# A change to a kernel

A Trainium2 kernel in raw Bass. Each change is traced through the code before it is run; then its result is given, and at the end why.

## The inputs

From the reference program:

~~~python
D_MODEL = 1024
BATCH = 1
SEQ = 1024
DEPTH = 1
N_META = 16
RWKV_HEADS = 8
HEAD_SIZE = 64
RWKV_WIDTH = RWKV_HEADS * HEAD_SIZE
CONV_GROUPS = 8
CONV_WIDTH = D_MODEL // 2
CONV_K = 3
DECAY_LORA = 64
AAA_LORA = 64
GATE_LORA = 128
N_EXPERTS = 32
TOP_K = 4
D_FF = D_MODEL
SWIGLU_ALPHA = 1.702
SWIGLU_LIMIT = 7.0
MOE_BLOCK = 128
NORM_EPS = 1e-5
LNX_EPS = 64e-5
IN_COLS = 3 * RWKV_WIDTH + 3 * CONV_WIDTH + 2 * D_MODEL
kernel_name = "hybrid_rwkv7_shortconv_moe_block"
_drawn_inputs = setup_inputs
def setup_inputs(seed: int = 0) -> dict:
    key = jax.random.key(seed)
    ks = iter(jax.random.split(key, 48))
    f32 = jnp.float32
    R, C, D = RWKV_WIDTH, CONV_WIDTH, D_MODEL
    def nrm(shape, scale):
        return scale * jax.random.normal(next(ks), shape, f32)
    def uni(shape):
        return jax.random.uniform(next(ks), shape, f32, 0.2, 0.8)
    n = jnp.arange(R, dtype=f32) / (R - 1)
    w0_base = (-6.5 + 5.0 * n ** 0.85)[None, :]
    return {
        "x": nrm((BATCH, SEQ, D), 1.0),
        "meta_tokens": nrm((N_META, D), 1.0),
        "ln1_g": 1.0 + nrm((DEPTH, D), 0.01),
        "w_in": nrm((DEPTH, D, IN_COLS), D ** -0.5),
        "mu_r": uni((DEPTH, R)),
        "mu_k": uni((DEPTH, R)),
        "mu_v": uni((DEPTH, R)),
        "mu_w": uni((DEPTH, D)),
        "mu_a": uni((DEPTH, D)),
        "mu_g": uni((DEPTH, D)),
        "w0": w0_base + nrm((DEPTH, R), 0.1),
        "w_w1": nrm((DEPTH, D, DECAY_LORA), D ** -0.5),
        "w_w2": nrm((DEPTH, DECAY_LORA, R), 0.1 * DECAY_LORA ** -0.5),
        "a0": nrm((DEPTH, R), 0.1),
        "w_a1": nrm((DEPTH, D, AAA_LORA), D ** -0.5),
        "w_a2": nrm((DEPTH, AAA_LORA, R), AAA_LORA ** -0.5),
        "w_g1": nrm((DEPTH, D, GATE_LORA), D ** -0.5),
        "w_g2": nrm((DEPTH, GATE_LORA, R), GATE_LORA ** -0.5),
        "k_k": 0.85 + nrm((DEPTH, R), 0.05),
        "k_a": 1.0 + nrm((DEPTH, R), 0.05),
        "r_k": nrm((DEPTH, R), 0.1),
        "lnx_g": 1.0 + nrm((DEPTH, R), 0.01),
        "lnx_b": nrm((DEPTH, R), 0.01),
        "w_o_rwkv": nrm((DEPTH, R, D), R ** -0.5),
        "conv_w": nrm((DEPTH, CONV_K, C), CONV_K ** -0.5),
        "w_o_conv": nrm((DEPTH, C, D), C ** -0.5),
        "w_o": nrm((DEPTH, D, D), D ** -0.5),
        "ln2_g": 1.0 + nrm((DEPTH, D), 0.01),
        "w_router": nrm((DEPTH, D, N_EXPERTS), D ** -0.5),
        "b_router": nrm((DEPTH, N_EXPERTS), 0.01),
        "w_e_gate": nrm((DEPTH, N_EXPERTS, D, D_FF), D ** -0.5),
        "b_e_gate": nrm((DEPTH, N_EXPERTS, D_FF), 0.01),
        "w_e_up": nrm((DEPTH, N_EXPERTS, D, D_FF), D ** -0.5),
        "b_e_up": nrm((DEPTH, N_EXPERTS, D_FF), 0.01),
        "w_e_down": nrm((DEPTH, N_EXPERTS, D_FF, D), D_FF ** -0.5),
        "b_e_down": nrm((DEPTH, N_EXPERTS, D), 0.01),
        "lnf_g": 1.0 + nrm((D,), 0.01),
    }
def setup_inputs(seed=0):
    import zlib
    import numpy as np
    out = dict(_drawn_inputs(seed))
    spreads = {}
    factors = {'mu_w': 8.0,
     'w_w1': 6.143,
     'w_w2': 4.264,
     'lnx_g': 13.944,
     'lnx_b': 13.353,
     'b_e_gate': 23.103,
     'b_e_up': 29.151,
     'b_e_down': 53.166,
     'lnf_g': 154.469,
     'ln2_g': 3.18,
     'b_router': 2.936}
    for name, (base, spread) in spreads.items():
        noise = np.random.default_rng([zlib.crc32(name.encode()), seed]).standard_normal(out[name].shape)
        drawn = base * np.exp(spread * noise) if base else spread * noise
        out[name] = jnp.asarray(drawn.astype(out[name].dtype))
    for name, factor in factors.items():
        out[name] = (out[name] * factor).astype(out[name].dtype)
    return out
~~~

## The kernel

This version passes the check below. Parts that the changes do not touch are left out, as marked.

~~~python
from contextlib import ExitStack
import concourse.bass as bass
from concourse import mybir
class Plan:
    def __init__(self, nc, at):
        self.nc, self.at = nc, at
    def __call__(self, name, shape, dt=mybir.dt.float32):
        size = 4
        for n in shape[1:]:
            size *= n
        t = self.nc.alloc_sbuf_tensor_at(name, shape, dt, offset=self.at)
        self.at += (size + 31) // 32 * 32
        return t[(slice(None),) * len(shape)]
def mixing_program(nc, ctx, a, bank, keep, shared):
# ... lines 15 to 20 left out
    D = 1024
    META = 16
    TOK = 1040
    NT = 10
    TP = TOK // NT
    KT = D // 128
    RW = 512
    NJ = RW // 128
    HS = 64
    NCH = 4
    CH = TOK // NCH
    NU = 2 * NT
    NB = NU // 4
# ... lines 34 to 37 left out
    def sem(name):
        return ctx.enter_context(nc.semaphore(name))
    ident, eps_t, h_all, zero_out, wo_add = shared['ident'], shared['eps_t'], shared['h_all'], shared['zero_out'], shared['wo_add']
    epsx_t = keep("epsx_t", [128, 1])
    dz = keep("dz", [128, 8])
# ... lines 43 to 45 left out
    AT = wk("AT", [TP, NU, 4, TP])
# ... lines 47 to 57 left out
    S = wk("S", [128, NT + 1, HS])
# ... lines 59 to 70 left out
    tmp = pr("tmp", [128, TOK])
# ... lines 72 to 101 left out
    com = Plan(nc, wk.at)
    xnT = com("xnT", [128, KT, TOK])
    yg = com("yg", [128, NJ, TOK])
    ring_at = com.at
    ring = com("ring", [128, 3, KT, 128])
    bones = com("bones", [128, 128])
    mask4 = com("mask4", [TP, 4, TP])
    mlev = com("mlev", [TP, LEVELS, 128])
    m0t = mlev[:, 0, :]
    id2 = com("id2", [128, HS])
    vec = com("vec", [128, 84])
    vj = com("vj", [128, 12])
    pc = com("pc", [128, NT])
# ... lines 115 to 122 stand in the diff
    rkb = com("rkb", [128, TOK])
    y_t = com("y_t", [128, TOK])
    ar = com("ar", [128, NT, 2, TP])
    zero = ar.rearrange("p c m t -> p (c m t)")
    bh = com("bh", [128, TOK])
    kh = com("kh", [128, TOK])
# ... lines 129 to 149 left out
    shared.update(mT=mT, wo_hi=wo_hi, wo_raw=wo_raw, wo_lo=wo_lo, m_hi=m_hi, m_lo=m_lo, WO_EARLY=WO_EARLY,
                  after_hi=wk.at + 4 * KT * D, after_wo=wo.at, rt_end=early_at)
# ... lines 152 to 177 left out
    PE_J += ([('xc', g) for g in range(3)] + [('xb', g) for g in range(5)]
# ... lines 179 to 181 left out
             + [('mean', c) for c in range(NCH)] + [('var', c) for c in range(NCH)])
    ACT_J = ([('p', 'k', c) for c in range(NCH)] + [(x, c) for c in range(NCH) for x in 'za'] + ['sq', 'E1', 'E2', 'E0', ('p', 'r', 0), ('p', 'r', 1)]
             + [('n', c) for c in range(NCH)] + [('p', 'r', 2), ('p', 'r', 3), ('p', 'v', 0), ('p', 'v', 1)]
# ... lines 185 to 194 stand in the diff
        if i + 2 < NB:
            DVE_J.append(('T', 0, i + 2))
        if i >= 1:
            DVE_J.append(('R',) + STEPS[i - 1])
            if STEPS[i - 1][0] < LEVELS - 2:
                DVE_J.append(('T',) + STEPS[i - 1])
# ... lines 201 to 207 stand in the diff
            assert len(self.labels) == len(labels)
        def done(self, eng, label, j, passed=None):
            eng.wait_ge(self.sem, j * len(self.labels) + self.labels[label] + 1)
            if passed is not None:
                eng.sem_inc(passed, 1)
        def mark(self, ins, label):
            assert self.labels[label] == self.next, label
            self.next = (self.next + 1) % len(self.labels)
            ins.then_inc(self.sem, 1)
    pe_j = Order(sem("pe_j"), PE_J)
    act_j = Order(sem("act_j"), ACT_J)
    dve_j = Order(sem("dve_j"), DVE_J)
    pool_j = Order(sem("pool_j"), POOL_J)
# ... lines 221 to 224 left out
    w2_in = sem("w2_in")
    ring_in = [sem(f"ring_in{s}") for s in range(3)]
# ... lines 227 to 248 left out
    pool_passed = sem("pool_passed")
    pe_passed = sem("pe_passed")
    col_free = sem("col_free")
    xm_hi_done = sem("xm_hi_done")
    xm_lo_done = sem("xm_lo_done")
    ring_hi_done = sem("ring_hi_done")
    ring_lo_done = sem("ring_lo_done")
# ... lines 256 to 262 stand in the diff
        return w[:, bass.ds(c0, n)].rearrange("(k p) c -> p k c", p=128)
    def x_tile(t):
# ... lines 265 to 267 left out
    def on_sync(sp):
# ... lines 269 to 273 left out
        for rows in shared['empty_rows']:
            sp.dma_start(rows, zero[0:rows.shape[0], 0:rows.shape[1]]).then_inc(zero_out, 16)
        def load(i, c0):
            sp.dma_start(ring[:, i, :, :], cols(w_in, c0)).then_inc(ring_in[i], 16)
        load(1, RW)
# ... lines 279 to 287 stand in the diff
            sp.wait_ge(k_ps, j * NCH + NCH)
            sp.sem_inc(sp_passed, 1)
            load(1, (j + 1) * 128 + RW)
            for i, x in ((0, 'r'), (2, 'v')):
                pe_j.done(sp, ('p', x, NCH - 1), j, sp_passed)
                load(i, (j + 1) * 128 + RW * i)
        sp.wait_ge(k_ps, NJ * NCH)
        load(1, RW * (3 + 1))
# ... lines 296 to 303 left out
        def load_gate(d, into, arrived, i):
            if i < 2:
                sp.dma_start(into[:, i, :, :], cols(w_in, d * 128 + 6 * RW + D * i)).then_inc(arrived[i], 16)
            else:
                sp.dma_start(into[:, 2, 0:4, :], cols(a['w_o_rwkv'], d * 128)).then_inc(arrived[2], 16)
                sp.dma_start(into[:, 2, 4:8, :], cols(a['w_o_conv'], d * 128)).then_inc(arrived[2], 16)
# ... lines 310 to 312 left out
        for i in range(3):
            sp.wait_ge(conv_ps, 12 * (NJ - 1) + 4 * i + 4)
            load_gate(0, ring, ring_in, i)
        sp.wait_ge(conv_step, 6 * NJ + 6)
# ... lines 317 to 330 left out
    def on_gpsimd(pool):
        n = [0]
        def step(ins):
            n[0] += 1
            ins.then_inc(pool_c, 1)
            pool.wait_ge(pool_c, n[0])
# ... lines 337 to 363 left out
        for c in range(NCH):
# ... lines 365 to 367 left out
            first = 1 if c == 0 else 0
            if first:
# ... lines 370 to 384 stand in the diff
            pool_j.done(pool, 'cols', j, pool_passed)
            for b in range(NB):
                dve_j.done(pool, ('A', 4 * b + 3), j, pool_passed)
                part = slice(4 * b, 4 * b + 4)
                pool_j.mark(nc.gpsimd.tensor_tensor(Tm[:, part, :], AT[:, part, 0, :], m0t[:, 0:TP].unsqueeze(1).to_broadcast([TP, 4, TP]),
                                                    ALU.mult), ('M0', b))
# ... lines 391 to 396 stand in the diff
        for t in range(NT):
            act.wait_ge(x_got[t], 16 * len(x_tile(t)))
            if t:
                act.wait_ge(sq0_done, t)
            nc.scalar.activation(junk[:, :], x_in[:, t, :], ACT.Square, accum_out=ss[:, t:t + 1]).then_inc(sq0_done, 1)
            act.wait_ge(sq0_done, t + 1)
            act.wait_ge(dve_c, 6)
            nc.scalar.activation(rstd[:, t:t + 1], ss[:, t:t + 1], ACT.Sqrt, bias=eps_t[0:TP, :], scale=1.0 / D
# ... lines 405 to 408 left out
        for c in range(NCH):
            t = slice(CH * c, CH * (c + 1))
            act.wait_ge(lora_ps, 2 * c + 1)
            nc.scalar.activation(lw[0:64, t], bank[c % 2][0:64, 0:CH], ACT.Tanh).then_inc(lora_done, 1)
            nc.scalar.activation(lw[64:128, t], bank[c % 2][64:128, 0:CH], ACT.Copy).then_inc(lora_done, 1)
# ... lines 414 to 427 stand in the diff
                                                bias=pj('w0')), ('z', c))
                act_j.mark(nc.scalar.activation(a_t[:, CH * c:CH * (c + 1)], bank[6 + c % 2][:, 0:CH], ACT.Sigmoid,
                                                bias=pj('a0')), ('a', c))
            dve_j.done(act, 'kkr', j)
            act_j.mark(nc.scalar.activation(nrm[:, :], kk[:, :], ACT.Square), 'sq')
            dve_j.done(act, 'csx', j)
            act_j.mark(nc.scalar.activation(e1[:, :], cs[:, :], ACT.Exp, scale=-DECAY), 'E1')
            act_j.mark(nc.scalar.activation(e2[:, :], cs[:, :], ACT.Exp, scale=DECAY), 'E2')
            act_j.mark(nc.scalar.activation(e0[:, :], tmp[:, :], ACT.Exp, scale=-DECAY), 'E0')
# ... lines 437 to 467 left out
            for g, (g0, g1) in enumerate(evac_groups()):
                pe_j.done(act, ('xc', g), j)
                act_j.mark(nc.scalar.activation(x1t[:, g0:g1, :], bank[4 + g % 2][:, 0:TP * (g1 - g0)].rearrange(
                    "p (c n) -> p c n", n=TP), ACT.Copy), ('xc', g))
            for g in range(5):
                pe_j.done(act, ('xb', g), j)
                act_j.mark(nc.scalar.activation(X[:, 4 * g:4 * g + 4, :], bank[6 + g % 2][0:TP, :].rearrange(
                    "p (u n) -> p u n", n=128), ACT.Copy), ('xb', g))
            for g, (g0, g1) in enumerate(evac_groups()):
# ... lines 477 to 484 stand in the diff
                                                bias=epsx_t[:, :], scale=1.0 / HS), ('var', c))
        def tokens_hi(c):
            nc.scalar.activation(xm_hi[:, :, CH * c:CH * (c + 1)], xnT[:, :, CH * c:CH * (c + 1)], ACT.Copy
                                 ).then_inc(xm_hi_done, 1)
        def weights_hi(i, arrived):
            act.wait_ge(ring_in[i], arrived)
            nc.scalar.activation(ring_hi[:, i, :, :], ring[:, i, :, :], ACT.Copy).then_inc(ring_hi_done, 1)
        def weights2_hi(i, arrived):
            act.wait_ge(ring2_in[i], arrived)
            nc.scalar.activation(ring2_hi[i][:, :, :], ring2[:, i, :, :], ACT.Copy).then_inc(ring2_hi_done, 1)
        act.wait_ge(col_free, NJ + 1)
        tokens_hi(0)
        weights_hi(0, 16 * NJ + 16)
        weights_hi(1, 16 * NJ + 16)
        for c in range(1, NCH):
            tokens_hi(c)
        with act.Fori(0, NJ) as j:
# ... lines 502 to 527 left out
    def on_vector(dve):
# ... lines 529 to 535 left out
        nc.vector.memset(eps_t[:, :], EPS).then_inc(dve_c, 1)
# ... lines 537 to 540 left out
        nc.vector.memset(pc[:, 1:2], 0.0).then_inc(col_free, 1)
# ... lines 542 to 567 left out
        def tt(label, out, a_, b_, op):
            dve_j.mark(nc.vector.tensor_tensor(out, a_, b_, op), label)
# ... lines 570 to 573 left out
        with dve.Fori(0, NJ) as j:
# ... lines 575 to 603 left out
            act_j.done(dve, 'E0', j)
            stt('at', ar[:, :, 0, :], chunks(kk[:, :]), -1.0, chunks(e0[:, :]), ALU.mult, ALU.mult)
            tt('ba', tmp[:, :], kk[:, :], a_t[:, :], ALU.mult)
            dve_j.done(dve, 'ba', j)
            tt('bh', bh[:, :], tmp[:, :], e2[:, :], ALU.mult)
            tt('kh', kh[:, :], k_t[:, :], e2[:, :], ALU.mult)
            dve_j.mark(nc.vector.tensor_copy(pc[:, :], chunks(e1[:, :])[:, :, TP - 1]), 'pc')
            shift_mix('r', r_t)
            dve_j.done(dve, 'r', j)
# ... lines 613 to 624 stand in the diff
                else:
# ... lines 626 to 633 stand in the diff
                    pe_j.done(dve, ('P', l, b), j)
                    if i >= 2:
# ... lines 636 to 640 left out
                    else:
                        tt(('P', l, b), P1[:, i % 2, :, :], src[0:TP, 0:4 * TP].rearrange("p (m t) -> p m t", m=4),
# ... lines 643 to 667 left out
            dve_j.mark(nc.vector.tensor_copy(S[:, 1, :], np_[:, 0, :]), ('S', 0))
# ... lines 669 to 673 left out
            for g in range(2):
                pe_j.done(dve, ('u', g), j)
                for h in range(2):
                    tt(('u', g, h), U.rearrange("p (c h) n -> p c h n", h=2)[:, 5 * g:5 * g + 5, h, :],
                       bank[2 + 2 * g + h][0:TP, 0:5 * HS].rearrange("p (c n) -> p c n", n=HS),
                       X.rearrange("p (c h) n -> p c h n", h=2)[:, 5 * g:5 * g + 5, h, HS:128], ALU.add)
            for c in range(NCH):
                pe_j.done(dve, ('bs', c), j)
                tt(('bo', c), kk[:, CH * c:CH * (c + 1)], bank[2 + c][:, 0:CH], v_t[:, CH * c:CH * (c + 1)], ALU.mult)
            for c in range(NCH):
                pe_j.done(dve, ('mean', c), j)
# ... lines 685 to 691 stand in the diff
            dve_j.done(dve, 'yn', j)
            dve_j.mark(nc.vector.tensor_scalar(y_t[:, :], y_t[:, :], pj('lnx_g'), pj('lnx_b'), ALU.mult, ALU.add), 'yaff')
            dve_j.done(dve, 'yaff', j)
            tt('ysum', y_t[:, :], y_t[:, :], kk[:, :], ALU.add)
            dve_j.done(dve, 'ysum', j)
            for c in range(NCH):
                pe_j.done(dve, ('g', c), j)
                tt(('yg', c), yg[:, bass.ds(j, 1), CH * c:CH * (c + 1)].rearrange("p a t -> p (a t)"),
                   bank[(0, 1, 6, 7)[c]][:, 0:CH], y_t[:, CH * c:CH * (c + 1)], ALU.mult)
            nc.vector.memset(dz[:, 0:1], 0.0).then_inc(col_free, 1)
# ... lines 702 to 714 left out
        dve.wait_ge(k_ps, NCH * (NJ + 1))
# ... lines 716 to 721 left out
        nc.vector.memset(dz[:, 1:2], 0.0).then_inc(conv_step, 4)
# ... lines 723 to 740 left out
        nc.vector.memset(dz[:, 2:3], 0.0).then_inc(gate_mul, 6)
# ... lines 742 to 760 left out
    def on_tensor(pe):
# ... lines 762 to 773 left out
        def mm(ps, lhsT, rhs, start=True, stop=True):
            return nc.tensor.matmul(ps, lhsT, rhs, start=start, stop=stop)
        def hp(h):
# ... lines 777 to 789 stand in the diff
            if c >= 2:
                pe.wait_ge(lora_done, 3 * (c - 1))
            pe.wait_ge(mix_done, 2 * c + 1)
            for k in range(KT):
                mm(bank[b][0:64, 0:CH], lraw[:, k, 0:64], xmix[:, b, 0, k, :], k == 0, k == KT - 1)
                ins = mm(bank[b][64:128, 0:CH], lraw[:, k, 64:128], xmix[:, b, 1, k, :], k == 0, k == KT - 1)
# ... lines 796 to 801 left out
        with pe.Fori(0, NJ) as j:
            pool_j.done(pe, 'wg2', j)
            pe.wait_ge(col_free, j + 1)
# ... lines 805 to 809 left out
            for q in range(2 * NCH):
                x, c = 'rv'[q // NCH], q % NCH
                if c == 0:
                    pe.wait_ge(ring_in['rkv'.index(x)], j * 16 + 16)
# ... lines 814 to 947 left out
            for g, (g0, g1) in enumerate(evac_groups()):
                for c in range(g0, g1):
                    for h in range(2):
                        ins = mm(y_at(c, h), U[:, 2 * c + h, :], AT[:, 2 * c + h, 1, :], False, c + 1 == g1)
                pe_j.mark(ins, ('y', g))
            for c in range(NCH):
                pe_j.mark(mm(bank[2 + c][:, 0:CH], bones[:, :], rkb[:, CH * c:CH * (c + 1)]), ('bs', c))
            act_j.done(pe, ('y', 2), j)
            for c in range(NCH):
                pe_j.mark(mm(bank[(0, 1, 6, 7)[c]][:, 0:CH], wg2j[:, :], lg[:, CH * c:CH * (c + 1)]), ('g', c))
# ... lines 958 to 971 stand in the diff
            mm(ps, w_hi, xm_lo[:, t[0], t[1]], False, False)
            return mm(ps, w_lo, xm_hi[:, t[0], t[1]], False, stop)
        with pe.Fori(0, NJ) as j:
# ... lines 975 to 986 left out
        pe.wait_ge(conv_step, 6 * NJ + 6)
        def gate_steps(dd):
            for s in range(2):
                if s == 0:
                    pe.wait_ge(ring_in[2], dd * 32 + 32 + 32 * NJ)
                    pe.wait_ge(ring_lo_done, dd * 2 + 3 * NJ + 2)
# ... lines 993 to 1015 left out
def experts_program(nc, ctx, a, bank, shared, out):
# ... lines 1017 to 1022 left out
    D = 1024
    META = 16
    TOK = 1040
    NT = 10
    TP = TOK // NT
    KT = D // 128
    E = 32
    TOPK = 4
# ... lines 1031 to 1033 left out
    ROWS = 128
    OV = 32
    WIDE = ROWS + OV
    MAXR = shared['rounds']
    SLOTS = shared['slots']
    MAXQ = 96
# ... lines 1040 to 1045 left out
    ident, eps_t, h_all, zero_out, wo_add = shared['ident'], shared['eps_t'], shared['h_all'], shared['zero_out'], shared['wo_add']
# ... lines 1047 to 1049 left out
    def sem(name):
        return ctx.enter_context(nc.semaphore(name))
# ... lines 1052 to 1056 left out
    table = sb("table", [1, MAXQ + 1], u32)
# ... lines 1058 to 1060 left out
    FT = (TOK - META) // 128
    h_fin = Plan(nc, shared['start'])("h_fin", [128, FT, D])
    fss = sb("fss", [128, FT])
    frs = sb("frs", [128, FT])
# ... lines 1065 to 1090 left out
    before = rt("before", [TP, NT + 1, E])
# ... lines 1092 to 1145 left out
    xo_rows = ex("xo_rows", [ROWS, D])
    bias_t = ex("bias_t", [128, D], f32r)
# ... lines 1148 to 1219 left out
    pads_done = sem("pads_done")
# ... lines 1221 to 1225 left out
    pool_passed = sem("pool_passed_e")
# ... lines 1227 to 1240 left out
    def on_sync(sp):
# ... lines 1242 to 1255 left out
        n_wide = sp.value_load(starts[0:1, MAXQ:MAXQ + 1], min_val=1, max_val=E)
        rounds = sp.value_load(table[0:1, MAXQ:MAXQ + 1], min_val=2, max_val=MAXR - 1)
# ... lines 1258 to 1267 left out
        def load_now(e_reg, j):
            w, kh, ch = piece_of(j)
            sp.dma_start(raw_piece(j).rearrange("p k c -> p (k c)"),
                         w[bass.ds(e_reg, 1), kh, ch, :, :].rearrange("a p c -> (a p) c")).then_inc(raw_in[j % NRAW], 16)
# ... lines 1272 to 1284 left out
        sp.wait_ge(y_out[0], rounds * 16 + 16)
        sp.sem_inc(sp_passed, 1)
        sp.wait_ge(y_out[1], n_wide * 32 + 32)
# ... lines 1288 to 1296 left out
        for s in range(NRAW):
            sp.wait_ge(raw_in[s], rounds * (16 * NPIECE // NRAW) + 16)
            sp.sem_inc(sp_passed, 1)
    def on_gpsimd(pool):
# ... lines 1301 to 1328 left out
        rows = slot_d.rearrange("(n q s) a -> n q (s a)", q=99, s=ROWS)
        for n in range((E + 1) * SLOTS // ROWS // 99):
            pool.dma_start(rows[n], no_slot.rearrange("q s a -> q (s a)")).then_inc(no_slot_out, 16)
        pool.wait_ge(no_slot_out, 16 * ((E + 1) * SLOTS // ROWS // 99))
        for t in range(NT):
            pool.wait_ge(dest_done, t + 1)
            pool.wait_ge(gate_done, t + 1)
            for k in range(TOPK):
                a = t * TOPK + k
# ... lines 1338 to 1351 stand in the diff
                nc.gpsimd.iota(part_ov[OV * c:OV * (c + 1), :], pattern=[[4, 2]], base=c, channel_multiplier=0).then_inc(pads_done, 1)
            pool.wait_ge(pads_done, 6)
            pool.dma_start(h_d[TOK:TOK + 64, :], xo_rows[OV:OV + 64, :]).then_inc(y_out[0], 16)
            for n in range(2):
                pool.dma_start(h_d[TOK + 64 + OV * n:TOK + 64 + OV * (n + 1), :], xo_rows[96:128, :]).then_inc(y_out[1], 16)
        def gather(r, wide):
            start = pool.value_load(starts[0:1, bass.ds(r, 1)], min_val=0, max_val=E * SLOTS)
            pool.dma_start(next_t, slot_d[bass.ds(start, ROWS), :]).then_inc(idx_in[0], 16)
# ... lines 1360 to 1371 stand in the diff
                nc.gpsimd.indirect_dma_start(out=xo_rows[0:OV, :], out_offset=None, in_=hn_d,
                                             in_offset=bass.IndirectOffsetOnAxis(ap=next_ov[0:OV, 0:1], axis=0)
                                             ).then_inc(rows_in[1], 16)
        def get_biases(r):
            e = pool.value_load(table[0:1, bass.ds(r, 1)], min_val=0, max_val=E - 1)
            pool.dma_start(bias_t[0:6, :], bias_d[bass.ds(e, 1), :, :].rearrange("a n c -> (a n) c")).then_inc(bias_got, 16)
# ... lines 1378 to 1384 stand in the diff
        nc.gpsimd.tensor_copy(mid_ov, next_ov).then_inc(mid_kept, 1)
        pool.wait_ge(mid_kept, 2)
# ... lines 1387 to 1389 left out
        for first, last, wide in ((0, n_wide, True), (n_wide, rounds, False)):
            with pool.Fori(first, last) as r:
                pool.wait_ge(y_out[0], r * 16 + 16)
                pool.wait_ge(y_out[1], r * 32 + 32 if wide else n_wide * 32 + 32)
                pool.sem_inc(pool_passed, 1)
                nc.gpsimd.tensor_copy(slot_t, mid_t).then_inc(slot_kept, 1)
                if wide:
# ... lines 1397 to 1399 left out
                    pool.sem_inc(pool_passed, 1)
# ... lines 1401 to 1403 left out
                else:
                    pool.wait_ge(slot_kept, r + n_wide + 1)
                pool.wait_ge(rows_in[0], r * 16 + 32)
                pool.wait_ge(rows_in[1], r * 16 + 32 if wide else n_wide * 16 + 32)
                pool.sem_inc(pool_passed, 1)
# ... lines 1409 to 1412 left out
                else:
                    pool.wait_ge(mid_kept, r + n_wide + 3)
                pool.sem_inc(pool_passed, 1)
                if wide:
                    pool.wait_ge(ov_used, r * NPIECE + 10)
                    pool.sem_inc(pool_passed, 1)
# ... lines 1419 to 1421 left out
                else:
# ... lines 1423 to 1425 left out
                    pool.sem_inc(pool_passed, 1)
                    get_biases(r + 1)
                pool.wait_ge(y_read[0], r * 2 + 4)
                pool.sem_inc(pool_passed, 1)
                nc.gpsimd.indirect_dma_start(out=h_d, out_offset=bass.IndirectOffsetOnAxis(ap=slot_t[:, 0:1], axis=0),
                                             in_=y_rows, in_offset=None, compute_op=ALU.add).then_inc(y_out[0], 16)
                if wide:
                    pool.wait_ge(y_read[1], r * 2 + 4)
                    pool.sem_inc(pool_passed, 1)
# ... lines 1435 to 1437 left out
        pool.wait_ge(bias_got, rounds * 16 + 16)
        pool.wait_ge(rows_in[0], rounds * 16 + 32)
        pool.sem_inc(pool_passed, 1)
    def on_scalar(act):
        def gate_exp(u):
            act.wait_ge(gexp_in, u + 1)
            nc.scalar.activation(gates[:, u, :], gates[:, u, :], ACT.Exp).then_inc(gexp_done, 1)
# ... lines 1445 to 1463 left out
        for t in range(NT + 1):
# ... lines 1465 to 1470 left out
            if t >= 1:
# ... lines 1472 to 1474 left out
                    act.wait_ge(logit_ps, u - 1)
                for h in range(2):
# ... lines 1477 to 1482 stand in the diff
                    act.wait_ge(sq_done, t)
                nc.scalar.activation(junk, h_all[:, t, :], ACT.Square, accum_out=ss[:, t:t + 1]).then_inc(sq_done, 1)
                act.wait_ge(sq_done, t + 1)
                nc.scalar.activation(rstd[:, t:t + 1], ss[:, t:t + 1], ACT.Sqrt, bias=eps_t[0:TP, :], scale=1.0 / D
# ... lines 1487 to 1494 stand in the diff
        rounds = act.value_load(table[0:1, MAXQ:MAXQ + 1], min_val=2, max_val=MAXR - 1)
# ... lines 1496 to 1520 left out
        for first, last, wide in ((0, n_wide, True), (n_wide, rounds, False)):
            with act.Fori(first, last) as r:
                for j in range(NPIECE):
# ... lines 1524 to 1529 left out
                    if j in (10, 11):
                        n = j - 10
                        if j == 10:
# ... lines 1533 to 1536 left out
                            else:
                                act.wait_ge(slot_kept, r + n_wide + 1)
# ... lines 1539 to 1570 left out
        for t in range(FT):
# ... lines 1572 to 1575 left out
            nc.scalar.activation(fin_junk, h_fin[:, t, :], ACT.Square, accum_out=fss[:, t:t + 1]).then_inc(fsq_done, 1)
# ... lines 1577 to 1579 left out
    def on_vector(dve):
# ... lines 1581 to 1590 left out
        def choose(u):
            dve.wait_ge(logit_ps, u + 1)
            nc.vector.tensor_tensor(lg[:, u % 2, :], bank[6 + u % 2][0:TP, 0:E], br_b, ALU.add).then_inc(lg_read, 1)
            dve.wait_ge(lg_read, u + 1)
            link(nc.vector.max(top_v[:, u, :], lg[:, u % 2, :]))
            link(nc.vector.max_index(top_i[:, u, :], top_v[:, u, :], lg[:, u % 2, :]))
            nc.vector.tensor_tensor(gates[:, u, :], top_v[:, u, 0:TOPK], top_v[:, u, 0:1].to_broadcast([TP, TOPK]),
                                    ALU.subtract).then_inc(gexp_in, 1)
            link(nc.vector.tensor_copy(top_f[:, u, :], top_i[:, u, 0:TOPK]))
            dve.wait_ge(pool_const, 6)
            link(nc.vector.tensor_tensor(onehot[:, u % 2, :, :], iota_e.unsqueeze(1).to_broadcast([TP, TOPK, E]),
                                         top_f[:, u, :].unsqueeze(2).to_broadcast([TP, TOPK, E]), ALU.is_equal))
            link(nc.vector.tensor_reduce(chosen[:, u, :], onehot[:, u % 2, :, :].rearrange("p k e -> p e k"), axis=AX.X, op=ALU.add))
            nc.vector.tensor_tensor(before[:, u + 1, :], before[:, u, :], chosen[:, u, :], ALU.add).then_inc(chosen_done, 1)
            dve.wait_ge(chosen_done, u + 1)
        def place(u):
            dve.wait_ge(rank_ps, u + 1)
            nc.vector.tensor_tensor(rank[:, u % 2, :], bank[6 + u % 2][0:TP, E:2 * E], first_slot, ALU.add).then_inc(rank_read, 1)
            dve.wait_ge(rank_read, u + 1)
            link(nc.vector.tensor_tensor(slot_at[:, u % 2, :, :], onehot[:, u % 2, :, :],
                                         rank[:, u % 2, :].unsqueeze(1).to_broadcast([TP, TOPK, E]), ALU.mult))
            link(nc.vector.tensor_reduce(dest_f[:, u, :], slot_at[:, u % 2, :, :], axis=AX.X, op=ALU.add))
            nc.vector.tensor_copy(dest[:, TOPK * u:TOPK * (u + 1)], dest_f[:, u, :]).then_inc(dest_done, 1)
            dve.wait_ge(gexp_done, u + 1)
            link(nc.vector.tensor_reduce(gsum[:, u:u + 1], gates[:, u, :], axis=AX.X, op=ALU.add))
            link(nc.vector.reciprocal(gsum[:, u:u + 1], gsum[:, u:u + 1]))
            dve.wait_ge(pool_const, 12)
            nc.vector.tensor_scalar(tok_gate[:, TOPK * u:TOPK * (u + 1), 1].bitcast(f32), gates[:, u, :], gsum[:, u:u + 1], None,
                                    ALU.mult).then_inc(gate_done, 1)
# ... lines 1620 to 1634 left out
        for t in range(NT):
            if t % 2 == 0:
                dve.wait_ge(h_in[t // 2], 48 if t == 0 else 32)
            for n in range(2):
# ... lines 1639 to 1644 stand in the diff
            if t == 0:
                dve.wait_ge(const_in, 48)
            if t >= 2:
                dve.wait_ge(hn_out[t % 2], 16 * (t // 2))
                dve.wait_ge(hnT_ps, t - 1)
            nc.vector.scalar_tensor_tensor(out=hn[:, t % 2, :], in0=h_all[:, t, :], scalar=rstd[:, t:t + 1], in1=g2_b,
# ... lines 1651 to 1660 stand in the diff
        place(NT - 2)
        choose(NT - 1)
        place(NT - 1)
# ... lines 1664 to 1697 left out
        nc.vector.tensor_copy(starts[0:1, 0:MAXQ], bank[3][0:1, 0:MAXQ]).then_inc(table_done, 1)
        dve.wait_ge(table_done, 1)
        n_wide = dve.value_load(starts[0:1, MAXQ:MAXQ + 1], min_val=1, max_val=E)
        rounds = dve.value_load(table[0:1, MAXQ:MAXQ + 1], min_val=2, max_val=MAXR - 1)
# ... lines 1702 to 1763 left out
        def finish(t):
            dve.wait_ge(fstd_done, t + 1)
            nc.vector.reciprocal(frs[:, t:t + 1], frs[:, t:t + 1]).then_inc(frs_done, 1)
# ... lines 1767 to 1771 left out
    def on_tensor(pe):
# ... lines 1773 to 1786 left out
        def rank_tile(u):
            pe.wait_ge(chosen_done, u + 1)
            if u == 0:
                pe.wait_ge(pool_const, 2)
                pe.wait_ge(dve_const, 1)
            if u >= 2:
                pe.wait_ge(rank_read, u - 1)
            ps = bank[6 + u % 2][0:TP, E:2 * E]
            nc.tensor.matmul(ps, tri, chosen[:, u, :], start=True, stop=False)
            nc.tensor.matmul(ps, ones[:, 0:TP], before[:, u, :], start=False, stop=True).then_inc(rank_ps, 1)
        for t in range(NT + 1):
# ... lines 1798 to 1804 stand in the diff
                if u >= 1:
                    pe.wait_ge(hnT_done, 2 * u)
                for k in range(KT):
# ... lines 1808 to 1813 stand in the diff
                if u == 0:
                    pe.wait_ge(const_in, 48)
# ... lines 1816 to 1829 left out
        n_wide = pe.value_load(starts[0:1, MAXQ:MAXQ + 1], min_val=1, max_val=E)
        rounds = pe.value_load(table[0:1, MAXQ:MAXQ + 1], min_val=2, max_val=MAXR - 1)
# ... lines 1832 to 1874 left out
        for first, last, wide in ((0, n_wide, True), (n_wide, rounds, False)):
# ... lines 1876 to 1937 left out
            if wide:
                pe.wait_ge(aov_done, n_wide * 2 + 1)
                pe.wait_ge(y_read[1], n_wide * 2 + 2)
                for f in range(2):
                    pe.wait_ge(xov_done[f], n_wide + 1)
                pe.sem_inc(pe_passed, 1)
    return on_sync, on_gpsimd, on_scalar, on_vector, on_tensor
def program(nc, a, out):
    f32 = mybir.dt.float32
    u32 = mybir.dt.uint32
    TOK, D, E, TOPK, ROWS = 1040, 1024, 32, 4, 128
    TP, NT = 104, 10
    MAXR = (TOK * TOPK + E * (ROWS - 1)) // ROWS + 2
    with ExitStack() as ctx:
        bank = [ctx.enter_context(nc.psum_tensor(f"bank{i}", [128, 512], f32)) for i in range(8)]
# ... lines 1953 to 1955 left out
        slot_d = nc.dram_tensor("slot_d", ((E + 1) * slots, 2), u32).ap()
# ... lines 1957 to 1963 left out
        shared['zero_out'] = ctx.enter_context(nc.semaphore("zero_out"))
        for name in ("wo_add", "gate_mul"):
            shared[name] = ctx.enter_context(nc.semaphore(name))
        shared["h_in"] = [ctx.enter_context(nc.semaphore(f"h_in{n}")) for n in range(NT // 2)]
        shared["wo_in"] = [ctx.enter_context(nc.semaphore(f"wo_in{n}")) for n in range(3)]
        empty_rows = [hn_d[TOK:TOK + ROWS, :]]
        shared.update(hn_d=hn_d, h_d=h_d, slot_d=slot_d, slots=slots, bias_d=bias_d, rounds=MAXR, empty_rows=empty_rows,
                      zeroed=16 * len(empty_rows))
# ... lines 1972 to 2019 left out
~~~

## The check

Each version is built for the chip and then run in the instruction-level simulator with its race detector on. The run must end, and the outputs must be finite and agree with the reference within bounds. A version can fail by a data race, a semaphore race, a deadlock, NaN or inf, wrong values, a read of memory that it has not written, or a refusal by the build. The simulator fills memory that was never written with NaN and refuses most reads of bytes that still belong to an earlier tile.

## Change 1, to the kernel above

~~~diff
--- before.py
+++ after.py
@@ -115,8 +115,8 @@
     J0 = com.at
     lw = com("lw", [128, TOK])
     lg = com("lg", [128, TOK])
-    w2 = com("w2", [128, RW])
-    wg2 = com("wg2", [128, RW])
+    w2 = com("w2", [128, RW + 128])
+    wg2 = com("wg2", [128, RW + 128])
     w2j = com("w2j", [128, 128])
     wg2j = com("wg2j", [128, 128])
     v_t = com("v_t", [128, TOK])
@@ -185,10 +185,10 @@
              + [('p', 'v', 2), ('p', 'v', 3)] + [('t', x, g) for x in TA for g in range(3)]
              + [('xa', g) for g in range(3)] + [('T', LEVELS - 2, b) for b in range(NB)]
              + [('xc', g) for g in range(3)] + [('xb', g) for g in range(5)]
-             + [('y', g) for g in range(3)] + ['ysq'] + [('var', c) for c in range(NCH)])
+             + [('y', g) for g in range(3)] + [('ysq', c) for c in range(NCH)] + [('var', c) for c in range(NCH)])
     DVE_J = (['k_d', 'k', 'kkr'] + [('cs', c) for c in range(NT)]
              + ['csx', 'km', 'kmod', 'nmax', 'nrec', 'kk', 'at', 'ba', 'bh', 'kh', 'pc', 'r_d', 'r', 'rkb', 'rt', 'v_d', 'v']
-             + [('A', u) for u in range(NU)] + [('T', 0, b) for b in range(2)])
+             + [x for u in range(NU) for x in [('A', u)] + ([('T', 0, (u - 11) // 4)] if u in (11, 15) else [])])
     for i in range(len(STEPS) + 1):
         if i < len(STEPS):
             DVE_J.append(('P',) + STEPS[i])
@@ -201,7 +201,7 @@
     DVE_J += ([('m', g) for g in range(2)] + [('nn', g) for g in range(2)] + ['S0'] + [('S', c) for c in range(NT)]
               + [('u', g, h) for g in range(2) for h in range(2)] + [('bo', c) for c in range(NCH)]
               + [('yc', c) for c in range(NCH)] + ['yrec', 'yn', 'yaff', 'ysum'] + [('yg', c) for c in range(NCH)])
-    POOL_J = ['vj', 'w2', 'wg2', 'rows', 'cols'] + [(x, b) for b in range(NB) for x in ('M0', 'R0')]
+    POOL_J = ['w2', 'wg2', 'vj', 'rows', 'cols'] + [(x, b) for b in range(NB) for x in ('M0', 'R0')]
     class Order:
         def __init__(self, sem, labels):
             self.sem, self.labels, self.next = sem, {x: i for i, x in enumerate(labels)}, 0
@@ -256,7 +256,6 @@
     ring2_hi_done = sem("ring2_hi_done")
     ring2_lo_done = sem("ring2_lo_done")
     k_ps = sem("k_ps")
-    late_free = sem("late_free")
     pbz = sem("pbz")
     w_in = a['w_in']
     def cols(w, c0, n=128):
@@ -279,9 +278,9 @@
         sp.dma_start(lraw[:, :, 0:64], cols(a['w_w1'], 0, 64)).then_inc(lora_in, 16)
         sp.dma_start(lraw[:, :, 64:128], cols(a['w_a1'], 0, 64)).then_inc(lora_in, 16)
         sp.dma_start(lraw[:, :, 128:256], cols(a['w_g1'], 0, 128)).then_inc(lora_in, 16)
-        sp.dma_start(w2[0:64, :], a['w_w2']).then_inc(w2_in, 16)
-        sp.dma_start(w2[64:128, :], a['w_a2']).then_inc(w2_in, 16)
-        sp.dma_start(wg2[:, :], a['w_g2']).then_inc(w2_in, 16)
+        sp.dma_start(w2[0:64, 0:RW], a['w_w2']).then_inc(w2_in, 16)
+        sp.dma_start(w2[64:128, 0:RW], a['w_a2']).then_inc(w2_in, 16)
+        sp.dma_start(wg2[:, 0:RW], a['w_g2']).then_inc(w2_in, 16)
         for i in (0, 2):
             load(i, RW * i)
         with sp.Fori(0, NJ - 1) as j:
@@ -370,15 +369,19 @@
                 nc.gpsimd.tensor_scalar(dx[:, 0, :, 0:1], xnT[:, :, 0:1], -1.0, None, ALU.mult).then_inc(dx_done, 1)
             nc.gpsimd.tensor_tensor(dx[:, c % 2, :, first:], xnT[:, :, CH * c + first - 1:CH * (c + 1) - 1],
                                     xnT[:, :, CH * c + first:CH * (c + 1)], ALU.subtract).then_inc(dx_done, 1)
+        step(nc.gpsimd.memset(w2[:, RW:], 0.0))
+        step(nc.gpsimd.memset(wg2[:, RW:], 0.0))
         pool.wait_ge(vec_done, 1)
         pool.wait_ge(w2_in, 48)
+        def own_columns(c0):
+            pool_j.mark(nc.gpsimd.tensor_copy(w2j[:, :], w2[:, c0]), 'w2')
+            pool_j.mark(nc.gpsimd.tensor_copy(wg2j[:, :], wg2[:, c0]), 'wg2')
+        own_columns(slice(0, 128))
         with pool.Fori(0, NJ) as j:
             pool.wait_ge(col_free, j + 1)
             pool.sem_inc(pool_passed, 1)
             pool_j.mark(nc.gpsimd.tensor_copy(vj[:, 0:10], vec[:, VEC['mu_r']:VEC['mu_r'] + 40].rearrange(
                 "p (a k) -> p a k", k=4)[:, :, bass.ds(j, 1)].rearrange("p a k -> p (a k)")), 'vj')
-            pool_j.mark(nc.gpsimd.tensor_copy(w2j[:, :], w2[:, bass.ds(j * 128, 128)]), 'w2')
-            pool_j.mark(nc.gpsimd.tensor_copy(wg2j[:, :], wg2[:, bass.ds(j * 128, 128)]), 'wg2')
             dve_j.done(pool, 'kh', j, pool_passed)
             pool_j.mark(nc.gpsimd.memset(Rw[96:128, :, :], 0.0), 'rows')
             pool_j.mark(nc.gpsimd.memset(Rw[0:96, :, TP:128], 0.0), 'cols')
@@ -391,6 +394,8 @@
                 pool_j.done(pool, ('M0', b), j, pool_passed)
                 pool_j.mark(nc.gpsimd.tensor_tensor(Rm[:, part, :], Tm[:, part, :], ident[0:TP, 0:TP].unsqueeze(1).to_broadcast([TP, 4, TP]),
                                                     ALU.add), ('R0', b))
+            pe_j.done(pool, ('g', NCH - 1), j, pool_passed)
+            own_columns(bass.ds(j * 128 + 128, 128))
     def evac_groups():
         return ((0, 4), (4, 8), (8, 10))
     def on_scalar(act):
@@ -414,14 +419,14 @@
             act.wait_ge(lora_ps, 2 * c + 2)
             nc.scalar.activation(lg[:, t], bank[6 + c % 2][:, 0:CH], ACT.Sigmoid).then_inc(lora_done, 1)
         with act.Fori(0, NJ) as j:
-            act.wait_ge(col_free, j + 1)
-            pool_j.done(act, 'vj', j)
             def project_out(x, c, bk):
                 act_j.mark(nc.scalar.activation(pb[:, 'rkv'.index(x), 2 + CH * c:2 + CH * (c + 1)], bank[bk][:, 0:CH], ACT.Copy),
                            ('p', x, c))
             for c in range(NCH):
                 act.wait_ge(k_ps, j * NCH + c + 1)
                 project_out('k', c, 2 + c)
+            act.wait_ge(col_free, j + 1)
+            pool_j.done(act, 'vj', j)
             for c in range(NCH):
                 pe_j.done(act, ('z', c), j)
                 act_j.mark(nc.scalar.activation(sg[:, CH * c:CH * (c + 1)], bank[c % 2][:, 0:CH], ACT.Sigmoid,
@@ -477,8 +482,9 @@
                 pe_j.done(act, ('y', g), j)
                 act_j.mark(nc.scalar.activation(y_t[:, TP * g0:TP * g1], bank[Y_BANK[g]][:, 0:TP * (g1 - g0)], ACT.Copy),
                            ('y', g))
-            dve_j.done(act, ('yc', NCH - 1), j)
-            act_j.mark(nc.scalar.activation(tmp[:, :], y_t[:, :], ACT.Square), 'ysq')
+            for c in range(NCH):
+                dve_j.done(act, ('yc', c), j)
+                act_j.mark(nc.scalar.activation(tmp[:, CH * c:CH * (c + 1)], y_t[:, CH * c:CH * (c + 1)], ACT.Square), ('ysq', c))
             for c in range(NCH):
                 pe_j.done(act, ('var', c), j)
                 act_j.mark(nc.scalar.activation(nrm[:, CH * c:CH * (c + 1)], bank[4 + c % 2][:, 0:CH], ACT.Sqrt,
@@ -613,12 +619,6 @@
             stt('rkb', rkb[:, :], r_t[:, :], pj('r_k'), k_t[:, :], ALU.mult, ALU.mult)
             tt('rt', ar[:, :, 1, :], chunks(r_t[:, :]), chunks(e1[:, :]), ALU.mult)
             shift_mix('v', v_t)
-            for u in range(NU):
-                pe_j.done(dve, ('A', u), j)
-                if u == 0:
-                    dve_j.done(dve, 'v', j)
-                tt(('A', u), AT[:, u, :, :], bank[4 + u % 4][0:TP, 0:4 * TP].rearrange("p (m t) -> p m t", m=4), mask4[:, :, :],
-                   ALU.mult)
             def transpose_blocks(l, b):
                 if l == 0:
                     pool_j.done(dve, ('R0', b), j)
@@ -626,8 +626,14 @@
                     dve_j.done(dve, ('R', l, b), j)
                 dve_j.mark(nc.vector.transpose(Tw[:, 4 * b:4 * b + 4, :].rearrange("p u n -> p (u n)"),
                                                Rw[:, 4 * b:4 * b + 4, :].rearrange("p u n -> p (u n)")), ('T', l, b))
-            for b in range(2):
-                transpose_blocks(0, b)
+            for u in range(NU):
+                pe_j.done(dve, ('A', u), j)
+                if u == 0:
+                    dve_j.done(dve, 'v', j)
+                tt(('A', u), AT[:, u, :, :], bank[4 + u % 4][0:TP, 0:4 * TP].rearrange("p (m t) -> p m t", m=4), mask4[:, :, :],
+                   ALU.mult)
+                if u in (11, 15):
+                    transpose_blocks(0, (u - 11) // 4)
             for i in range(len(STEPS) + 1):
                 if i < len(STEPS):
                     l, b = STEPS[i]
@@ -685,7 +691,6 @@
                 stt(('yc', c), y_t[:, CH * c:CH * (c + 1)], bank[2 + c][:, 0:CH], -1.0 / HS, y_t[:, CH * c:CH * (c + 1)],
                     ALU.mult, ALU.add)
             act_j.done(dve, ('var', NCH - 1), j)
-            nc.vector.memset(dz[:, 3:4], 0.0).then_inc(late_free, 1)
             dve_j.mark(nc.vector.reciprocal(nrm[:, :], nrm[:, :]), 'yrec')
             dve_j.done(dve, 'yrec', j)
             tt('yn', y_t[:, :], y_t[:, :], nrm[:, :], ALU.mult)
@@ -777,13 +782,13 @@
             return slice(HS * h, HS * (h + 1))
         def tp(c):
             return slice(TP * c, TP * (c + 1))
-        def project_keys():
-            for c in range(NCH):
-                for k in range(KT):
-                    ins = mm(bank[2 + c][:, 0:CH], ring[:, 1, k, :], xnT[:, k, CH * c:CH * (c + 1)], k == 0, k == KT - 1)
-                ins.then_inc(k_ps, 1)
+        def project_keys(c):
+            for k in range(KT):
+                ins = mm(bank[2 + c][:, 0:CH], ring[:, 1, k, :], xnT[:, k, CH * c:CH * (c + 1)], k == 0, k == KT - 1)
+            ins.then_inc(k_ps, 1)
         pe.wait_ge(ring_in[1], 16)
-        project_keys()
+        for c in range(NCH):
+            project_keys(c)
         pe.wait_ge(lora_in, 48)
         for c in range(NCH):
             b = c % 2
@@ -958,14 +963,20 @@
             for c in range(NCH):
                 dve_j.done(pe, ('bo', c), j)
                 pe_j.mark(mm(bank[2 + c][:, 0:CH], bones[:, :], y_t[:, CH * c:CH * (c + 1)]), ('mean', c))
-            act_j.done(pe, 'ysq', j)
+            pe.wait_ge(ring_in[1], j * 16 + 32)
+            dve_j.done(pe, ('yc', 0), j)
+            project_keys(0)
             for c in range(NCH):
+                act_j.done(pe, ('ysq', c), j)
+                if c == 0:
+                    dve_j.done(pe, ('yc', NCH - 1), j)
                 if c >= 2:
                     act_j.done(pe, ('var', c - 2), j)
                 pe_j.mark(mm(bank[4 + c % 2][:, 0:CH], bones[:, :], tmp[:, CH * c:CH * (c + 1)]), ('var', c))
-            pe.wait_ge(late_free, j + 1)
-            pe.wait_ge(ring_in[1], j * 16 + 32)
-            project_keys()
+            project_keys(1)
+            for c in (2, 3):
+                act_j.done(pe, ('var', c), j)
+                project_keys(c)
         pe.wait_ge(col_free, NJ + 1)
         def three(ps, w_hi, w_lo, t, start, stop):
             mm(ps, w_hi, xm_hi[:, t[0], t[1]], start, False)
@@ -1338,14 +1349,10 @@
                 nc.gpsimd.indirect_dma_start(out=slot_d, out_offset=bass.IndirectOffsetOnAxis(ap=dest[:, a:a + 1], axis=0),
                                              in_=tok_gate[:, a, :], in_offset=None).then_inc(scattered, 16)
         pool.wait_ge(table_done, 1)
-        n_wide = pool.value_load(starts[0:1, MAXQ:MAXQ + 1], min_val=1, max_val=E)
-        rounds = pool.value_load(table[0:1, MAXQ:MAXQ + 1], min_val=2, max_val=MAXR - 1)
         pool.wait_ge(scattered, 16 * NT * TOPK)
         pool.wait_ge(hn_out[0], 16 * (NT // 2))
         pool.wait_ge(hn_out[1], 16 * (NT // 2))
         def make_pads():
-            nc.gpsimd.memset(xo_rows, 0.0).then_inc(pads_done, 1)
-            nc.gpsimd.memset(bias_t.bitcast(f32), 0.0).then_inc(pads_done, 1)
             nc.gpsimd.iota(part_ov, pattern=[[4, 2]], base=0, channel_multiplier=0).then_inc(pads_done, 1)
             pool.wait_ge(pads_done, 3)
             for c in range(1, 4):
@@ -1360,12 +1367,13 @@
             if wide:
                 for c in range(4):
                     pool.dma_start(next_ov[OV * c:OV * (c + 1), :], slot_d[bass.ds(start + ROWS, OV), :]).then_inc(idx_in[1], 16)
-            if isinstance(r, int) and r == 0:
-                make_pads()
             pool.wait_ge(idx_in[0], r * 16 + 16)
             pool.sem_inc(pool_passed, 1)
             nc.gpsimd.indirect_dma_start(out=x_rows, out_offset=None, in_=hn_d,
                                          in_offset=bass.IndirectOffsetOnAxis(ap=next_t[:, 0:1], axis=0)).then_inc(rows_in[0], 16)
+            if isinstance(r, int) and r == 0:
+                nc.gpsimd.memset(xo_rows, 0.0).then_inc(pads_done, 1)
+                pool.wait_ge(pads_done, 1)
             if wide:
                 pool.wait_ge(idx_in[1], r * 64 + 64)
                 pool.sem_inc(pool_passed, 1)
@@ -1378,7 +1386,12 @@
         h_parts = h_d.rearrange("t (m x) -> (t m) x", x=128)
         pool.wait_ge(bias_out, 96)
         gather(0, True)
+        nc.gpsimd.memset(bias_t.bitcast(f32), 0.0).then_inc(pads_done, 1)
+        pool.wait_ge(pads_done, 2)
         get_biases(0)
+        n_wide = pool.value_load(starts[0:1, MAXQ:MAXQ + 1], min_val=1, max_val=E)
+        rounds = pool.value_load(table[0:1, MAXQ:MAXQ + 1], min_val=2, max_val=MAXR - 1)
+        make_pads()
         pool.wait_ge(rows_in[0], 16)
         pool.wait_ge(rows_in[1], 16)
         nc.gpsimd.tensor_copy(mid_t, next_t).then_inc(mid_kept, 1)
@@ -1477,6 +1490,9 @@
                     nc.scalar.activation(hnT[:, u % 2, 4 * h:4 * h + 4, :],
                                          bank[4 + h][:, 0:4 * TP].rearrange("p (k t) -> p k t", k=4),
                                          ACT.Copy).then_inc(hnT_done, 1)
+            if 2 <= t < NT:
+                gate_exp(t - 2)
+                nc.scalar.activation(frs[:, 0:1], eps_t[:, :], ACT.Sqrt)
             if t < NT:
                 act.wait_ge(wo_add, 2 * (t + 1))
                 if t >= 1:
@@ -1487,8 +1503,8 @@
                                      ).then_inc(std_done, 1)
             if t + 2 < NT:
                 split_m_hi(t + 2)
-            if t >= 2:
-                gate_exp(t - 2)
+            if t == NT - 1:
+                gate_exp(NT - 2)
         gate_exp(NT - 1)
         act.wait_ge(table_done, 1)
         n_wide = act.value_load(starts[0:1, MAXQ:MAXQ + 1], min_val=1, max_val=E)
@@ -1639,6 +1655,10 @@
                 dve.wait_ge(wo_ps, 2 * t + n + 1)
                 nc.vector.tensor_tensor(h_all[:, t, 512 * n:512 * (n + 1)], bank[2 * (t % 2) + n][0:TP, :],
                                         h_all[:, t, 512 * n:512 * (n + 1)], ALU.add).then_inc(wo_add, 1)
+                if n == 0 and t >= 2:
+                    place(t - 2)
+            if t == NT - 1:
+                choose(t - 1)
             dve.wait_ge(std_done, t + 1)
             nc.vector.reciprocal(rstd[:, t:t + 1], rstd[:, t:t + 1]).then_inc(rstd_done, 1)
             dve.wait_ge(rstd_done, t + 1)
@@ -1651,10 +1671,8 @@
                                            op0=ALU.mult, op1=ALU.mult).then_inc(hn_done, 1)
             if t + 2 < NT:
                 split_m_lo(t + 2)
-            if t >= 1:
+            if 1 <= t < NT - 1:
                 choose(t - 1)
-            if t >= 2:
-                place(t - 2)
             if t == 4:
                 dve.wait_ge(bias_hi_done, 1)
                 nc.vector.tensor_tensor(bias_lo, bias_rows, bias_hi.bitcast(f32), ALU.subtract).then_inc(bias_lo_done, 1)
@@ -1798,7 +1816,7 @@
             u = t - 1
             if t < NT:
                 project_out(t, 0)
-            if t >= 2:
+            if 2 <= t < NT:
                 rank_tile(t - 2)
             if t >= 1:
                 pe.wait_ge(hn_done, u + 1)
@@ -1808,6 +1826,8 @@
                     ins = nc.tensor.transpose(bank[4 + k // 4][:, (k % 4) * TP:(k % 4 + 1) * TP],
                                               hn[:, u % 2, k * 128:(k + 1) * 128], ident[0:TP, 0:TP])
                 ins.then_inc(hnT_ps, 1)
+            if t == NT:
+                rank_tile(NT - 2)
             if t < NT:
                 project_out(t, 1)
             if t >= 1:
~~~

### Trace

1. Hunks in order.
   - `w2`, `wg2` grow to `[128, RW + 128]`, 512 bytes each; everything after them in `com` shifts by up to 1024 bytes.
   - `ACT_J`: `'ysq'` becomes four labels. `DVE_J`: `('T',0,0)` and `('T',0,1)` move to after A 11 and A 15. `POOL_J`: `'w2','wg2'` precede `'vj'`.
   - `late_free` is removed. The w2 DMAs write `0:RW`.
   - Pool zeroes the pads; `own_columns` runs once before the loop and at each trip's end.
   - ACT evacuates keys (banks 2-5 to `pb`) before `col_free`; the squares are per chunk.
   - DVE emits the transposes inside the A loop and drops the `late_free` memset.
   - PE splits `project_keys` by chunk around the var matmuls (banks 2-5).
   - Experts, Pool: value loads and pad writes move (`pads_done`, `xo_rows`, `bias_t`, `part_ov`).
   - Experts, ACT/DVE/PE: `gate_exp`, `place`, `choose`, `rank_tile` move; a dummy Sqrt writes `frs[:, 0:1]`.

2. Pool labels. The preamble marks w2, wg2 (next = 2). The body marks vj, rows, cols, five M0/R0 pairs (next wraps to 0), then w2, wg2 (next = 2). With 15 labels, `pool_j.done(pe, 'wg2', j)` waits for 15j+2: for j=0 the preamble supplies it, for j=1 the tail of trip 0 makes 17. `vj` is 15j+3, and ACT waits on that label. The counts agree.

3. Pad bytes. At j=3 the copy reads columns 512 to 639, which `step(nc.gpsimd.memset(w2[:, RW:], 0.0))` and its wg2 twin wrote with a wait. The loads stop at RW. Initialisation and bounds close.

4. Is `w2j` free when overwritten? The tail waits for `pe_j.done(pool, ('g', NCH - 1), j, pool_passed)`. PE matmuls complete in program order, as the Trainium skill's TensorE page states, so the z, a and g reads are finished. Next trip's PE waits for wg2. Inside the loop the copies are ordered both ways.

5. What follows the last copy, at j=3? Pool waits only for g 3, then writes `w2j`, `wg2j` and reads `w2`, `wg2`. DVE waits for the same g 3, does yg 3 and increments `col_free`. So `col_free` = NJ+1 no longer implies that Pool has finished. Formerly Pool's last operation in a trip was R0, which DVE's transposes consumed, so `col_free` covered it transitively.

6. Who acts on `col_free` NJ+1? `act.wait_ge(col_free, NJ + 1)` followed by `tokens_hi(0)`, which writes `xm_hi`, and `weights_hi`, which writes `ring_hi`; PE waits the same way. No printed wait in that phase looks at `pool_j` again, and the added copies have no consumer after j=3. The question is whether a late buffer shares these bytes. `J0 = com.at` records the address directly before `lw, lg, w2, wg2, w2j, wg2j`.

7. How much storage do the late buffers need? A [128, 8, 1040] four-byte tensor is 33,280 bytes per partition, so `xm_hi` and `xm_lo` take 66,560. `ring_hi` and `ring2` add 12,288 each, 24,576 in all. `yg` (16,640) and `ring` (12,288) stay alive beside them, and `mT` is further storage. The SBUF page of the Trainium skill gives about 208 KiB usable. From J0, `lw..wg2j` is now 8,320 + 5,120 + 1,024 = 14,464 bytes, all dead after the loop for its old users. Reuse from J0 is strongly indicated; the placement lines are left out, so the overlap is likely rather than proven. If it holds, Pool's final copies are unordered with the new writer.

8. Split keys. `project_keys(0)` writes bank 2 after yc 0, its last reader. Var 0 and 1 use banks 4 and 5 after `('yc', NCH - 1)`. Keys 1 uses bank 3, whose reader yc 1 precedes yc 3. Keys 2 and 3 wait for ACT var 2 and 3 on banks 4 and 5. This replaces `late_free` exactly. `ring_in[1]` reaches 80 by five loads and PE needs 3*16+32 = 80; SP's reload waits for all four `k_ps` counts. This closes.

9. Early key evacuation. ACT writes `pb` for trip j+1 after waiting on DVE yc of trip j, and DVE read that k slot long before yc. ACT first uses `vj` at z, after the moved waits. Closed.

10. Per-chunk squares. ACT reads `y_t` chunk c after yc c; PE reads the `tmp` chunk after ysq c. ACT issues all four squares before its var waits, so PE's var 2 waiting for ACT var 0 makes no cycle.

11. Transposes. T 0 after A 11 needs R0 0, which needs A 3; T 1 after A 15 needs A 7. Pool gets both without waiting on T. The generated labels match the emission order.

12. Experts pads. xo memset is pads 1, bias memset 2, iota 3, three more 6. The `xo_rows` gather and `get_biases` follow waits 1 and 2; the h_d pad stores follow 6. The value loads still follow `table_done` and precede first use. Closed.

13. Router, trip t=2. ACT's `gate_exp(0)` needs choose 0 from DVE trip 1. DVE's `place(0)` needs rank 0, issued by PE after `project_out(2,0)`, and `gexp_done` 1. ACT then waits for `wo_add` 6, which follows `place(0)`. No cycle. A middle trip t=5 is the same with place 3 before choose 4; `onehot` slots 1 and 0 differ.

14. Tail. At t=9 DVE runs place 7 and choose 8 before `std_done`. PE's logits 8 need `hn` 8 and ACT's copies, both earlier. ACT supplies std before `gate_exp(8)`. At t=10 PE's transposes need `hn` 9, then rank 8, then logits 9; DVE's place 8 follows `hn` 9. Each tile occurs once, and these orders make no cycle.

15. The dummy Sqrt reads `eps_t`, filled by `nc.vector.memset(eps_t[:, :], EPS)`, and `frs` has 128 partitions. Each rewrite is separated by the `sq_done` t+1 wait on a Square issued later on ScalarE, a strict FIFO. The operands are legal.

16. Weighing. Labels, banks and the router order close. The open fault is the extra `own_columns` at j=3: nothing printed makes `col_free` NJ+1 wait for it, while storage from J0 onward is the natural home of the next phase. If shared, the race detector meets unordered Pool and ACT/DVE/DMA accesses there first. Whether the bytes really overlap rests on omitted placements, so the forecast is a data race with moderate confidence.

Verdict before the run: it fails with a data race (chance of passing: 43 in 100).

### Result

The version failed with a data race.

~~~text
RaceCondition: Single-core race (core 0)
WRITE(xm_hi_122) without proper synchronization with prior op READ(wg2_112) which is Pool instruction #106, but this WRITE is only synchronized with Pool instructions through #104.
Prior Instruction I-1005 :  PL TensorCopy out=[dt.float32@wg2j_114_set:[[128, 128], [1, 128]]] in=[dt.float32@wg2_112_set:R[Pool_tmp_1006][[640, 128], [1, 128]]]  update:S[pool_j]++1
Current Instruction I-1889 : ACT Activation wait:S[col_free]>=5 out=[dt.float32r@xm_hi_122_set:[[8320, 128], [1040, 8], [1, 260]]] in=[dt.float32@xnT_99_set:[[8320, 128], [1040, 8], [1, 260]], 0, 1, 0] func=ActivationFunctionType.Copy  update:S[xm_hi_done]++1
~~~

## Trying a fix

Step 5 found this fault: `TensorCopy` #106 reads `wg2_112` in the tail's `own_columns`, while ScalarE's wait `col_free`>=5 covers Pool only through #104 before `xm_hi_122` is written. DVE must await that `'wg2'` before `col_free`, covering every engine that relies on it.

~~~diff
--- before.py
+++ after.py
@@ -704,4 +704,5 @@
                 tt(('yg', c), yg[:, bass.ds(j, 1), CH * c:CH * (c + 1)].rearrange("p a t -> p (a t)"),
                    bank[(0, 1, 6, 7)[c]][:, 0:CH], y_t[:, CH * c:CH * (c + 1)], ALU.mult)
+            pool_j.done(dve, 'wg2', j + 1)
             nc.vector.memset(dz[:, 0:1], 0.0).then_inc(col_free, 1)
         def tokens_lo(c):
~~~

The new wait is for 15(j+1)+2 = 15j+17, exactly the count after the tail's wg2 copy, 62 at j=3. Pool reaches it after g 3 without needing the next `col_free`, so there is no cycle; the next `vj` increment follows that `col_free` and cannot disturb the wait. Every engine that waits for `col_free` inherits the order. The remaining risk is a left-out late writer that skips `col_free`, or a hidden fault in the experts. Chance of passing: 83 in 100.

The patched version passed the check.

The run confirms that the wait cures the fault, with every later user of `col_free` covered; the patched version was not run on a chip. The extra order applies in all four trips, though the first three did not need it: there DVE's raise of `col_free` can no longer run ahead of Pool's copies. The unused last copy stays; leaving it out at j=3 would be another place to mend.

## Why change 1 failed

The deciding rule is the detector's: a write to shared bytes needs an order after the earlier read, and a semaphore carries only the work of its raiser and what the raiser has waited for. Before the change, DVE's wait for `R0` put that order into `col_free`. On a chip the late read itself would only give wrong values to `wg2j`, which nobody reads any more; the writes of the late copies can matter more. If `xm_hi` starts at `J0` (placement left out), `w2j` and `wg2j` lie wholly in its k=3 block: the first 80 bytes of `w2j` fall in the part that `tokens_hi(0)` writes, and the rest of both in the part of `tokens_hi(1)`. Late copies could overwrite tokens already written there; neither delay nor harm was measured.

The trace in hindsight. The forecast was right. Step 5 decided it, and step 6 found the waits that rely on `col_free`. Steps 6 and 7 rested on left-out placements; the message settles that `xm_hi` and `wg2` share bytes. Step 7's sums recount: 14,464 and 33,280 bytes.

Step 8 is false in "This replaces `late_free` exactly". `late_free` held all four key chunks until `('var', 3)`; now chunk 0 waits for yc 0, chunk 1 follows the var matmuls (and so ACT's var 0 and 1), and only chunks 2 and 3 wait for ACT's var 2 and 3. Its bank argument stands, and the patched version keeps that order. The label count in step 2 (15 per trip) is right.

To carry over. When a loop's per-trip work is moved to the trip's end to prefetch the next, check the last trip: if its unused prefetch is kept, whatever reuses the storage afterwards must be ordered after it, through the semaphore that frees the storage or by another wait.
